# A change to a kernel

A Trainium2 kernel in raw Bass. Each change is traced through the code before it is run; then its result is given, and at the end why.

## The inputs

From the reference program:

~~~python
D_MODEL = 2048
BATCH = 1
SEQ = 256
DEPTH = 1
POOL_WIDTH = D_MODEL // 2
POOL_WINDOWS = (2, 4, 8, 16)
POOL_GROUP = POOL_WIDTH // len(POOL_WINDOWS)
LRU_WIDTH = D_MODEL // 2
LRU_HEADS = 8
LRU_HEAD_DIM = LRU_WIDTH // LRU_HEADS
CONV_WIDTH = 4
LRU_C = 8.0
MIX_WIDTH = POOL_WIDTH + LRU_WIDTH
IN_PROJ_WIDTH = POOL_WIDTH + 2 * LRU_WIDTH
PEER_HEADS = 8
PEER_N_KEYS = 128
PEER_N_EXPERTS = PEER_N_KEYS * PEER_N_KEYS
PEER_D_KEY = 256
PEER_HALF = PEER_D_KEY // 2
PEER_TOPK = 16
PEER_CHUNK = 128
EPS = 1e-6
CHUNK = 64
Q_BLOCK = 128
SB_HEADS = 8
SB_HEAD_DIM = 128
D_SB = SB_HEADS * SB_HEAD_DIM
D_CONV = D_MODEL // 2
CONV_WIDTH_2 = 31
D_FF = 4 * D_MODEL
IN_SPLITS = (D_SB, D_SB, D_SB, D_CONV, D_CONV, D_MODEL, D_MODEL)
D_IN = sum(IN_SPLITS)
_drawn_inputs = setup_inputs
def setup_inputs(seed=0):
    out = dict(first_inputs(seed))
    for name, value in second_inputs(seed + 1).items():
        if name != "x":
            out[name + "_2"] = value
    return out
def setup_inputs(seed=0):
    import zlib
    import numpy as np
    out = dict(_drawn_inputs(seed))
    spreads = {}
    factors = {'pool_b': 3.428,
     'gate_a_b': 22.026,
     'gate_x_b': 21.4,
     'g_pre_mix_2': 3.081,
     'g_conv_ln_2': 46.533,
     'b_conv_ln_2': 44.447,
     'g_post_mix_2': 10.321,
     'g_pre_mlp_2': 32.573,
     'g_post_mlp_2': 62.31,
     'b_in_2': 4.02,
     'b_dw_2': 5.443}
    for name, (base, spread) in spreads.items():
        noise = np.random.default_rng([zlib.crc32(name.encode()), seed]).standard_normal(out[name].shape)
        drawn = base * np.exp(spread * noise) if base else spread * noise
        out[name] = __import__('jax').numpy.asarray(drawn.astype(out[name].dtype))
    for name, factor in factors.items():
        out[name] = (out[name] * factor).astype(out[name].dtype)
    return out
~~~

## The kernel

This version passes the check below. Parts that the changes do not touch are left out, as marked.

~~~python
from contextlib import ExitStack
import concourse.bass as bass
from concourse import mybir
from concourse.alu_op_type import AluOpType as ALU
F32 = mybir.dt.float32
F32R = mybir.dt.float32r
U32 = mybir.dt.uint32
ACT = mybir.ActivationFunctionType
AX = mybir.AxisListType
T = 256
NRAW = 3
NW = 5
# ... lines 13 to 17 left out
COL0 = {}
NCOL = 0
for _n, _c in COLS:
    COL0[_n] = NCOL
    NCOL += _c
CI, CTRI, CONE, CIOTA, CRC, CEND = 0, 128, 256, 384, 512, 576
class Engine:
    def __init__(self, sem):
        self.sem, self.n, self.ops, self.waited = sem, 0, [], {}
    def wait(self, *tokens):
        for sem, value in tokens:
            if self.waited.get(sem.name, 0) < value:
                self.waited[sem.name] = value
                self.ops.append(lambda e, sem=sem, value=value: e.wait_ge(sem, value))
    def __call__(self, fn, *tokens):
# ... lines 33 to 35 left out
        self.ops.append(lambda e: fn(e).then_inc(sem, 1))
        return (self.sem, self.n)
    def dma(self, fn, sem, count, *tokens):
        self.wait(*tokens)
        self.ops.append(lambda e: fn(e).then_inc(sem, 16))
        return (sem, 16 * count)
# ... lines 42 to 44 left out
class Ring:
    def __init__(self, bufs):
        self.bufs, self.free, self.at = bufs, [[] for _ in bufs], -1
    def next(self):
        self.at = (self.at + 1) % len(self.bufs)
        return self.at
def build(nc, ins, out):
    ctx = ExitStack()
    with ctx:
        def sb(name, shape, dt=F32):
            return ctx.enter_context(nc.sbuf_tensor(name, shape, dt))
# ... lines 56 to 69 left out
        X = sb("X", [128, 16, T])
        zb = region(32768, "zb_mem",
                    [("ZB", [128, 16, 512], F32R)],
                    [("zb_pad0", [128, 16, T], F32), ("S1", [128, 8, T], F32), ("W1", [128, 8, T], F32)],
                    [("stage0", [128, 8, 16, 16], F32), ("stage1", [128, 8, 16, 16], F32),
                     ("oneA0", [128, 8, 128], F32), ("oneA1", [128, 8, 128], F32),
                     ("IJG", [128, 3, T], F32), ("TS", [128, 2, 128], F32), ("TP", [128, 2, 128], U32),
                     ("sel", [128, 3, 2, 128], F32)],
                    [("qkv", [128, 4, 3, T], F32), ("VT", [128, 4, T], F32), ("zs0", [128, 2, 384], F32),
                     ("zs1", [128, 2, 384], F32), ("sp0", [128, 2, 384], F32), ("sp1", [128, 2, 384], F32),
                     ("mask", [128, 384], F32), ("neg", [128, 384], F32)])
        ry = region(16384, "y_mem",
                    [("Y", [128, 16, T], F32)],
                    [("poolw", [128, 4, 2, 256], F32), ("gaw", [128, 8, 128], F32), ("gxw", [128, 8, 128], F32)],
                    [("y_pad1", [128, 8, T], F32), ("upa", [128, 2, 272], F32), ("upb", [128, 2, 272], F32)],
                    [("y_pad0", [128, 8, T], F32), ("keys", [128, 16, 128], F32)],
                    [("O", [128, 8, T], F32), ("CV", [128, 8, T], F32)])
        rr = region(39 * 1024, "rr_mem",
                    [("XC", [128, 8, T], F32), ("rg", [128, 8, T], F32), ("ig", [128, 8, T], F32),
                     ("gl", [128, 8, T], F32), ("XL0", [128, 260], F32), ("XL1", [128, 260], F32),
# ... lines 90 to 96 stand in the diff
                     ("cd0", [128, 16, 16], F32), ("cd1", [128, 16, 16], F32), ("tpa", [128, 2, 128], U32),
                     ("tpf", [128, 2, 128], F32), ("sm", [128, 4, 16], F32)],
                    [("rr_pad4", [128, 16, T], F32), ("oneB0", [128, 8, 128], F32), ("oneB1", [128, 8, 128], F32)],
                    [("U1", [128, 16, T], F32), ("U2", [128, 16, T], F32)],
                    [("SGS", [128, 16, T], F32), ("SGC", [128, 16, T], F32),
                     ("UC0", [128, 288], F32), ("UC1", [128, 288], F32), ("UC2", [128, 288], F32),
                     ("UC3", [128, 288], F32), ("UC4", [128, 288], F32)])
        con = sb("con", [128, CEND])
        col = sb("col", [128, NCOL])
# ... lines 106 to 112 stand in the diff
        tS = Ring([sb(f"tS{i}", [128, T]) for i in range(4)])
        tQ = Ring([sb(f"tQ{i}", [128, T]) for i in range(2)])
        GB = Ring([ctx.enter_context(nc.psum_tensor(f"G{i}", [128, 512], F32)) for i in range(4)])
        MB = Ring([ctx.enter_context(nc.psum_tensor(f"M{i}", [128, 512], F32)) for i in range(4)])
        scr = nc.dram_tensor("g_scratch", [8, 128, T * 16], F32, kind="Internal").ap()
        ident, tri, ones, iota = (con[:, c:c + 128] for c in (CI, CTRI, CONE, CIOTA))
        iota16 = con[:, CIOTA:CIOTA + 16]
        ZB, Y = zb["ZB"], ry["Y"]
        def C(name, i=0):
            return col[:, COL0[name] + i:COL0[name] + i + 1]
        PE, A, D, P = (Engine(sem(n)) for n in ("s_pe", "s_act", "s_dve", "s_pool"))
        SP = Engine(sem("s_sp"))
        s_raw = [sem(f"s_raw{i}") for i in range(NRAW)]
        s_in = {n: sem(f"s_{n}") for n in ("con", "col", "mask", "poolw", "gaw", "gxw", "keys")}
        s_x = [sem(f"s_x{i}") for i in range(4)]
        s_st = [sem("s_st0"), sem("s_st1")]
        s_gc, s_out = sem("s_gc"), sem("s_out")
        def tt(o, a, b, op):
            return lambda e: e.tensor_tensor(o, a, b, op)
# ... lines 132 to 135 left out
        def stt(o, a, s, b, op0, op1):
            return lambda e: e.scalar_tensor_tensor(out=o, in0=a, scalar=s, in1=b, op0=op0, op1=op1)
        def act(o, i, f, **k):
            return lambda e: e.activation(o, i, f, **k)
        def mm(o, l, r, start, stop):
            return lambda e: e.matmul(o, l, r, start=start, stop=stop, skip_group_check=True)
# ... lines 142 to 147 left out
        ld = {}
        xcut = (0, 2, 6, 11, 16)
        ldx = []
# ... lines 151 to 160 left out
        units = []
# ... lines 162 to 165 left out
        def unit2(w, m, Z, evac, order=((0, range(8)), (1, range(8))), kbase=0):
            hs = []
            for n, (kh, kks) in enumerate(order):
                hs.append((w[m, kbase + kh], Z, kh, list(kks), 0, n == 0, n == 1))
            unit(hs, evac)
        ready_a, ready_b = [[] for _ in range(16)], [[] for _ in range(16)]
        mm_half = {}
        w_tok = {}
        def prep(h):
# ... lines 175 to 177 left out
            src = halves[h][0]
            ld_tok = SP.dma(lambda e: e.dma_start(raw[r][:, :], src), s_raw[r], h // NRAW + 1,
                            *(w_tok[h - NRAW] if h >= NRAW else []))
            free = [mm_half[h - NW]] if h >= NW else []
            rw = raw[r][:, :].rearrange("p (k n) -> p k n", k=8)
            a = A(act(hi[w][:, :, :], rw, ACT.Copy), ld_tok, *free)
            c = pool_share(h // 2)
            toks = [a]
            if c < 8:
                toks.append(D(tt(lo[w][:, 0:8 - c, :], rw[:, 0:8 - c, :], hi[w][:, 0:8 - c, :].bitcast(F32), ALU.subtract), a))
            if c:
# ... lines 189 to 195 stand in the diff
            for h in range(a, b):
                _, Z, kh, kks, bk, start, stop = halves[h]
                if bk not in banks:
                    banks[bk] = GB.next()
                g = banks[bk]
                G = GB.bufs[g]
                PE.wait(*w_tok[h])
                if start:
                    PE.wait(*GB.free[g])
                ready = ready_a if Z is ZA else ready_b
                w = h % NW
                for n, kk in enumerate(kks):
                    k = 8 * kh + kk
                    PE.wait(*ready[k])
                    f = many(mm(G[:, 0:512], hi[w][:, kk, :], Z[:, k, :], start and n == 0, False),
                             mm(G[:, 0:256], lo[w][:, kk, :], Z[:, k, 0:256], False, stop and n == 7))
                    if n < 7:
# ... lines 213 to 218 stand in the diff
            i = tA.next()
            k = {} if scale is None else {"scale": scale}
            return i, A(act(tA.bufs[i][:, :], G[:, 256:512], ACT.Copy, **k), tok, *tA.free[i])
        def join(bank, i, a, dst, *tokens):
            G, g, tok = bank
            d = D(tt(dst, G[:, 0:256], tA.bufs[i][:, :], ALU.add), a, *tokens)
# ... lines 225 to 227 left out
        def join_s(bank, i, a):
            j = tS.next()
            return j, join(bank, i, a, tS.bufs[j][:, :], *tS.free[j])
        def split(Z, ready, k, src, scale, *tokens):
            if scale is None:
                a = A(act(Z[:, k, 0:256], src, ACT.Copy), *tokens)
                d = D(tt(Z[:, k, 256:512], src, Z[:, k, 0:256].bitcast(F32), ALU.subtract), a)
            else:
                a = A(act(Z[:, k, 0:256], src, ACT.Copy, scale=scale), *tokens)
                d = D(stt(Z[:, k, 256:512], src, scale, Z[:, k, 0:256].bitcast(F32), ALU.mult, ALU.subtract), a)
            ready[k] = [a, d]
            return d
        acc_free = [[], []]
        acc_tok = [None, None]
        def add_square(n, first, src, *tokens):
            if first:
                acc_tok[n] = A(act(acc[n][:, :], src, ACT.Square), *tokens, *acc_free[n])
                return acc_tok[n]
            q = tQ.next()
            t = A(act(tQ.bufs[q][:, :], src, ACT.Square), *tokens, *tQ.free[q])
            acc_tok[n] = P(tt(acc[n][:, :], acc[n][:, :], tQ.bufs[q][:, :], ALU.add), t, acc_tok[n])
            tQ.free[q] = [acc_tok[n]]
            return t
        def mean_of(src, *tokens):
            m = MB.next()
            t = PE(mm(MB.bufs[m][:, 0:256], ones, src, True, True), *tokens, *MB.free[m], ld["con"])
            return m, t
        def rstd(n, dst, count, *tokens):
            m, t = mean_of(acc[n][:, :], acc_tok[n])
            acc_free[n] = [t]
# ... lines 258 to 264 stand in the diff
        rtok = {}
        XC, rg, ig, gl, S1, W1 = (rr[n] if n in rr else zb[n] for n in ("XC", "rg", "ig", "gl", "S1", "W1"))
        XL = Ring([rr["XL0"], rr["XL1"]])
        UPr = Ring(UP)
        pad_tok = [P(lambda e, b=b: e.memset(b[:, 0:3], 0.0)) for b in (rr["XL0"], rr["XL1"])]
        upad = [P(lambda e, b=b: e.memset(b[:, :, 0:16], 0.0)) for b in UP]
        def start_x():
            for i in range(4):
                for k in range(xcut[i], xcut[i + 1]):
                    split(ZA, ready_a, k, X[:, k, :], C("g1", k), ldx[i], ld["col"])
# ... lines 275 to 281 left out
        def first_norm():
            rtok["R1"] = rstd(0, R1[:, :], 2048)
        at(post, 1, first_norm)
        hold[0] = 2
        sg_tok, xc_tok, gl_tok = {}, {}, {}
        def evac_lru_x(j):
            def ev(u, banks):
# ... lines 289 to 299 left out
                def gates():
                    m = MB.next()
                    M = MB.bufs[m]
# ... lines 303 to 311 left out
        def evac_gate(j):
            def ev(u, banks):
# ... lines 314 to 323 left out
        def evac_pool(g, mi):
            def ev(u, banks):
# ... lines 326 to 340 left out
        def pool_tail(g, x, b, toks, u):
            nonlocal up_busy
            src, t, w, n, bufs = b, toks, 1, 0, [upa, upb]
            while w < (2, 4, 8, 16)[g]:
                dst = bufs[n % 2]
                t = [D(tt(dst[:, :, 2 * w:272], src[:, :, 2 * w:272], src[:, :, w:272 - w], ALU.add), *t, *([sg_tok[7]] if up_busy == [sg_tok] else up_busy))]
                up_busy = []
                src, w, n = dst, 2 * w, n + 1
            dst = bufs[n % 2]
            rcg = con[:, CRC + 16 * g:CRC + 16 * g + 16].unsqueeze(1).broadcast_to([128, 2, 16])
            t1 = D(tt(dst[:, :, 16:32], src[:, :, 16:32], rcg, ALU.mult), *t, ld["con"])
# ... lines 352 to 355 left out
            def dense():
                nonlocal up_busy
                m = MB.next()
                M = MB.bufs[m]
# ... lines 360 to 366 left out
                for mi in range(2):
                    k = 2 * g + mi
                    s = tS.next()
                    S = tS.bufs[s]
# ... lines 371 to 405 left out
        def evac_wout(m):
            def ev(u, banks):
                i, a = low(banks[0])
                s, d = join_s(banks[0], i, a)
                b = tS.bufs[s]
                p = P(tt(X[:, m, :], b[:, :], X[:, m, :], ALU.add), d)
                tS.free[s] = [p]
                x_tok[m] = p
                add_square(0, m == 0, X[:, m, :], p)
                yield
                yield
                split(ZA, ready_a, m, X[:, m, :], C("g2", m), p, mm_half[2 * 24 - 1])
            return ev
        order = ((0, (6, 7, 4, 5, 2, 3, 0, 1)), (1, range(8)))
        for m in range(16):
            unit2(ins["w_out"], m, ZB, evac_wout(m), order)
        def norm2():
            rtok["R2"] = rstd(0, R2[:, :], 2048)
        at(post, 41, norm2)
        hold[40] = 42
        ld_keys = {}
# ... lines 427 to 433 stand in the diff
        QT = Ring([tS.bufs[0]])
        q_tok, q_buf, key_bank, key_tok = {}, {}, {}, {}
        NEG = -3.0e38
        zb_old = []
        def top16(jobs, width):
            rs = [mr.next() for _ in jobs]
            R = [mr.bufs[r][:, 0:width] for r in rs]
            d = [D(lambda e, v=v, src=src: e.max(v[:, 0:8], src), *toks) for src, v, i, toks in jobs]
            f = [D(lambda e, n=n, v=v, src=src: e.match_replace(R[n], v[:, 0:8], src, NEG), d[n], *mr.free[rs[n]])
                 for n, (src, v, i, toks) in enumerate(jobs)]
            for n, (src, v, i, toks) in enumerate(jobs):
                D(lambda e, i=i, v=v, src=src: e.max_index(i[:, 0:8], v[:, 0:8], src), d[n])
            g = [D(lambda e, n=n, v=v: e.max(v[:, 8:16], R[n]), f[n]) for n, (src, v, i, toks) in enumerate(jobs)]
            for n, (src, v, i, toks) in enumerate(jobs):
# ... lines 448 to 450 left out
        def evac_wq(h, half):
            def ev(u, banks):
# ... lines 453 to 458 left out
                def scores():
                    m = key_bank[h, half] = MB.next()
                    M = MB.bufs[m]
# ... lines 462 to 467 left out
                def route():
                    m = key_bank[h, half]
                    M = MB.bufs[m]
# ... lines 471 to 478 left out
        rk, ck = {}, {}
        def cand(h):
            jobs = []
            for t in range(2):
                c = cd.next()
                b = cd.bufs[c]
                v1 = Vk[:, t, h, 0, :].unsqueeze(2).broadcast_to([128, 16, 16])
                v2 = Vk[:, t, h, 1, :].unsqueeze(1).broadcast_to([128, 16, 16])
                p = P(tt(b[:, :, :], v1, v2, ALU.add), rk[h, 0], rk[h, 1], *cd.free[c])
                jobs.append((b[:, :, :].rearrange("p a b -> p (a b)"), TS[:, t, 16 * h:16 * h + 16],
                             TP[:, t, 16 * h:16 * h + 16], [p]))
            ck[h] = top16(jobs, 256)
            cd.free[0] = cd.free[1] = [ck[h]]
        for h in range(8):
            for half in range(2):
                unit2(ins["wq"], 2 * h + half, ZA, evac_wq(h, half))
        U0 = len(units)
        dec = {}
        def decode_a(t):
            a = P(lambda e: e.tensor_copy(If[:, t, :, :, :], Ik[:, t, :, :, :]), rk[7, 1])
            d = D(ts(rr["tpa"][:, t, :], TP[:, t, :], 4, ALU.logical_shift_right), ck[7])
            dec["pa", t] = D(lambda e: e.tensor_copy(sel[:, 0, t, :], rr["tpa"][:, t, :]), d)
            d = D(ts(rr["tpa"][:, t, :], TP[:, t, :], 15, ALU.bitwise_and), dec["pa", t])
# ... lines 502 to 605 stand in the diff
        def evac_u(jc, j):
            def ev(u, banks):
                i, a = low(banks[0])
                s, d = join_s(banks[0], i, a)
                b = tS.bufs[s]
                p = P(tt(b[:, :], b[:, :], R2[:, :], ALU.mult), d)
# ... lines 612 to 618 stand in the diff
                    a = A(act(b[:, :], b[:, :], ACT.Gelu_apprx_tanh), p)
# ... lines 620 to 640 stand in the diff
                b = tA.bufs[i]
                p = P(tt(b[:, :], b[:, :], X[:, m, :], ALU.add), a)
                d = join(banks[0], i, p, X[:, m, :])
                x_tok[m] = d
                yield
                if jc == 7:
                    add_square(0, m == 0, X[:, m, :], d)
                    p = A(act(X[:, m, :], X[:, m, :], ACT.Copy, scale=C("gf", m)), d)
                    add_square(1, m == 0, X[:, m, :], p)
                    x_tok[m] = p
                    yield
                    split(ZA, ready_a, m, X[:, m, :], C("gpm", m), p, last_zA[0])
            return ev
        last_zA = [None]
        def chunk_u(jc):
            s = len(units)
            for j in range(16):
                unit2(ins["pu"], 16 * jc + j, ZA, evac_u(jc, j))
            if jc == 7:
                at(pre, len(units), lambda: last_zA.__setitem__(0, mm_half[units[s + 15][1] - 1]))
            return s
        def chunk_v(jc):
# ... lines 663 to 677 stand in the diff
            split_a(0)
# ... lines 679 to 686 stand in the diff
            chunk_u(jc)
            chunk_v(jc)
        F0 = len(units)
        def norm_f():
            t = rstd(0, R3[:, :], 2048)
            rtok["RF"] = t
            m, t2 = mean_of(acc[1][:, :], acc_tok[1])
            acc_free[1] = [t2]
            j = tS.next()
            b = tS.bufs[j]
            p = P(tt(b[:, :], R3[:, :], R3[:, :], ALU.mult), t, *tS.free[j])
            d = D(tt(b[:, :], MB.bufs[m][:, 0:256], b[:, :], ALU.mult), p, t2)
            MB.free[m] = [d]
            a = A(act(b[:, :], b[:, :], ACT.Sqrt, scale=1.0 / 2048, bias=C("eps")), d)
# ... lines 701 to 712 stand in the diff
        zb_dead = {}
        def open_f():
            last = mm_half[units[F0 - 1][1] - 1]
            zb_dead[0] = last
            zb_dead["mask"] = A.dma(lambda e: e.dma_start(zb["mask"][:, :], ins["con"][:, CEND:CEND + 384]),
                                    s_in["mask"], 1, last)
            zb_dead["mask"] = A.dma(lambda e: e.dma_start(zb["neg"][:, :], ins["con"][:, CEND + 384:CEND + 768]),
                                    s_in["mask"], 2, last)
            for i in range(5):
                ucpad.append(P(lambda e, i=i: e.memset(rr[f"UC{i}"][:, 0:30], 0.0), gc["free"][0]))
        ucpad = []
        at(pre, F0, open_f)
# ... lines 725 to 727 left out
        def evac_glu_b(j):
            def ev(u, banks):
# ... lines 730 to 740 left out
        def evac_glu_a(j):
            def ev(u, banks):
# ... lines 743 to 771 left out
        def evac_qkv(h, w):
            def ev(u, banks):
# ... lines 774 to 789 left out
        def attention(h0):
# ... lines 791 to 800 left out
            for h in (h0, h0 + 1):
                m = MB.next()
                M = MB.bufs[m]
# ... lines 804 to 818 left out
            for h in (h0, h0 + 1):
                n = h - h0
                m = MB.next()
                M = MB.bufs[m]
# ... lines 823 to 832 left out
            M = MB.bufs[m]
# ... lines 834 to 847 left out
        def evac_sig(dst, n, bcol):
            def ev(u, banks):
# ... lines 850 to 855 left out
                a = A(act(dst[:, n, :], b[:, :], ACT.Sigmoid, bias=C("b_in", bcol)), p)
                tS.free[s] = [a]
                sg2[dst.name, n] = a
            return ev
# ... lines 860 to 865 left out
        FG = len(units)
        for n in range(16):
            unit2(ins["w_in2"], 40 + n, ZA, evac_sig(rr["SGS"], n, 40 + n))
            unit2(ins["w_in2"], 56 + n, ZA, evac_sig(rr["SGC"], n, 56 + n))
        for s in range(F0 + 2, FG + 14):
            at(post, s, lambda: conv_step(5))
# ... lines 872 to 880 stand in the diff
        def ln_sub():
            for j in range(8):
                p = P(tt(CV[:, j, :], CV[:, j, :], Rn[0][:, :], ALU.subtract), ln["mu"])
                add_square(0, j == 0, CV[:, j, :], p)
            ln["c"] = p
        def ln_rstd():
            ln["r"] = rstd(0, Rn[0][:, :], 1024, ln["c"])
        def ln_mul():
            ln["x"] = D(tt(CV[:, :, :], CV[:, :, :], Rn[0][:, :].unsqueeze(1).broadcast_to([128, 8, T]), ALU.mult), ln["r"])
        def ln_silu(j0):
            for j in range(j0, j0 + 4):
                a = A(act(CV[:, j, :], CV[:, j, :], ACT.Silu, scale=C("gcl", j), bias=C("bcl", j)), ln["x"])
                split(ZB, ready_b, 8 + j, CV[:, j, :], None, a, av_last[0])
        def o_split(j0):
# ... lines 895 to 906 stand in the diff
        merged = []
        def evac_merge(m):
            def ev(u, banks):
                s1, s2 = rr["SGS"], rr["SGC"]
                i, a = low(banks[0])
                s, d = join_s(banks[0], i, a)
                b = tS.bufs[s]
# ... lines 914 to 916 left out
                c = tS.bufs[r]
                yield
                p2 = P(tt(c[:, :], c[:, :], s2[:, m, :], ALU.mult), d, sg2["SGC", m])
                p = P(tt(b[:, :], b[:, :], c[:, :], ALU.add), p, p2)
                tS.free[r] = [p]
                merged[:] = [p]
                yield
                tS.free[s] = [split(ZA, ready_a, m, b[:, :], None, p, mm_half[units[H0 - 1][1] - 1])]
            return ev
        for m in range(16):
            unit([(ins["w_sc"][m, 0], ZB, 0, list(range(8)), 0, True, True),
                  (ins["w_sc"][m, 1], ZB, 1, list(range(8)), 1, True, True)], evac_merge(m))
        W0 = len(units)
        y_tok = {}
        def evac_wo(m):
            def ev(u, banks):
                i, a = low(banks[0])
                d = join(banks[0], i, a, Y[:, m, :], *ready_b[0], *ready_b[7], *ready_b[15])
                y_tok[m] = d
                add_square(0, m == 0, Y[:, m, :], d)
# ... lines 937 to 942 stand in the diff
                       ALU.mult), ld["col"])
        for m in range(16):
            unit2(ins["w_o"], m, ZA, evac_wo(m))
        M0 = len(units)
        def post_mix():
            r = rstd(0, R1[:, :], 2048, ln["x"])
            last = mm_half[units[M0 - 1][1] - 1]
            U1, U2 = rr["U1"], rr["U2"]
            hi_tok = {}
            def lows(n):
                k = slice(2 * n, 2 * n + 2)
                d = D(tt(ZA[:, k, 256:512], U2[:, k, :], ZA[:, k, 0:256].bitcast(F32), ALU.subtract), hi_tok[n])
                ready_a[2 * n] = ready_a[2 * n + 1] = [hi_tok[n], d]
            for n in range(8):
                k = slice(2 * n, 2 * n + 2)
                d = D(tt(U2[:, k, :], U2[:, k, :], R1[:, :].unsqueeze(1).broadcast_to([128, 2, T]), ALU.mult), r,
                      *u_tok[2 * n], *u_tok[2 * n + 1])
                t = (P if n % 2 else D)(tt(U2[:, k, :], U2[:, k, :], U1[:, k, :], ALU.add), d)
                hi_tok[n] = A(act(ZA[:, k, 0:256], U2[:, k, :], ACT.Copy), t, last)
                if n:
                    lows(n - 1)
# ... lines 964 to 975 stand in the diff
                    x_tok[m], y_tok[m] = p, t
            acc_tok[0] = D(lambda e: e.tensor_reduce(acc[0][:, :], Y[:, :, :].rearrange("p k t -> p t k"), AX.X, ALU.add),
                           t, *acc_free[0])
            for m in range(16):
                y_tok[m] = acc_tok[0]
# ... lines 981 to 988 stand in the diff
                s, d = join_s(banks[0], i, a)
                b = tS.bufs[s]
                p = P(tt(b[:, :], b[:, :], R3[:, :], ALU.mult), d, rtok["R3"])
                yield
                d = D(stt(b[:, :], b[:, :], 0.0, b[:, :], ALU.max, ALU.mult), p)
                yield
                before = [d_last[c - 1]] if c else [mm_half[units[W0 - 1][1] - 1]]
                tS.free[s] = [split(ZB, ready_b, j, b[:, :], None, d, *before)]
            return ev
        d_last = {}
        def evac_down(c, m):
            def ev(u, banks):
                i, a = low(banks[0])
                b = tA.bufs[i]
                if c:
                    a = P(tt(b[:, :], b[:, :], Y[:, m, :], ALU.add), a, y_tok[m])
                d = join(banks[0], i, a, Y[:, m, :], y_tok[m])
                y_tok[m] = d
# ... lines 1007 to 1010 left out
            return ev
        for c in range(4):
            for j in range(16):
                unit2(ins["w_up"], 16 * c + j, ZA, evac_up(c, j))
            s = len(units)
            for m in range(16):
                unit2(ins["w_down"], m, ZB, evac_down(c, m), kbase=2 * c)
            at(pre, len(units), lambda c=c, s=s: d_last.__setitem__(c, mm_half[units[s + 15][1] - 1]))
        def finish():
            r = rstd(0, R1[:, :], 2048)
            for n in range(8):
                k = slice(2 * n, 2 * n + 2)
                d = D(tt(Y[:, k, :], Y[:, k, :], R1[:, :].unsqueeze(1).broadcast_to([128, 2, T]), ALU.mult), r,
                      y_tok[2 * n], y_tok[2 * n + 1])
                t = (P if n % 3 == 1 else D)(tt(X[:, k, :], X[:, k, :], Y[:, k, :], ALU.add), d, x_tok[2 * n + 1])
                o = SP.dma(lambda e, k=k: e.dma_start(out[:, k, :], X[:, k, :]), s_out, n + 1, t)
            SP.wait(o)
        def prelude():
            start_x()
# ... lines 1030 to 1036 stand in the diff
            t = A(act(sp4[:, 0, :], lam, ACT.Abs), ld["col"])
            t = A(act(sp4[:, 0, :], sp4[:, 0, :], ACT.Exp, scale=-1.0), t)
            t = A(act(sp4[:, 0, :], sp4[:, 0, :], ACT.Ln, bias=1.0), t)
            t2 = D(ts(sp4[:, 1, :], lam, -1.0, ALU.mult, 0.0, ALU.max), ld["col"])
            t = D(tt(sp4[:, 1, :], sp4[:, 1, :], sp4[:, 0, :], ALU.add), t, t2)
            t = D(ts(sp4[:, 2, :], sp4[:, 1, :], 4.0, ALU.mult), t)
            ini['sp'] = D(ts(sp4[:, 1, :], sp4[:, 1, :], -8.0, ALU.mult), t)
        prelude()
        N = len(units)
        nxt = 3
        waiting = []
        for u in range(N + 1):
            if u:
                waiting.append((u - 1, banks))
            evs = []
            while waiting and hold.get(waiting[0][0], 0) <= u:
                w, b = waiting.pop(0)
                evs.append(units[w][2](u, b))
            for ev in evs[:-1]:
                for _ in ev:
                    pass
            ev = evs[-1] if evs else iter(())
# ... lines 1059 to 1100 left out
    before = (i[:, None] < i[None, :]).astype(f)
# ... lines 1102 to 1149 left out
~~~

## The check

Each version is built for the chip and then run in the instruction-level simulator with its race detector on. The run must end, and the outputs must be finite and agree with the reference within bounds. A version can fail by a data race, a semaphore race, a deadlock, NaN or inf, wrong values, a read of memory that it has not written, or a refusal by the build. The simulator fills memory that was never written with NaN and refuses most reads of bytes that still belong to an earlier tile. The race detector takes semaphore waits and drains, with what follows from them, as order. Queue order serves between TensorE's matmuls and transposes, except in the row-tile case below; on another engine it does not order a compute instruction's write after an earlier compute instruction's read, whatever the distance. It also counts as data races, when nothing orders them, two engines on one PSUM bank and 32-partition quadrant, reads included; two matmuls from different row tiles of one tiling mode into one bank and quadrant; and two Pool instructions in which different Q7 cores both read or both write the same 16 partitions, the cores being counted from each operand's start partition. A wait on an engine's compute instruction covers its earlier compute instructions. Most reads of SBUF or PSUM bytes last written under another tensor's name are refused, padding included.

## Change 1, to the kernel above

~~~diff
--- before.py
+++ after.py
@@ -90,7 +90,7 @@
                      ("UP0", [128, 2, 272], F32), ("UP1", [128, 2, 272], F32)],
                     [("rr_pad0", [128, 8, T], F32), ("sqx", [128, 16, T], F32)],
                     [("A1", [128, 16, T], F32), ("Gc", [128, T, 16], F32)],
-                    [("rr_pad1", [128, 16, T], F32), ("eq", [128, 8, 16, 16], F32), ("Vk", [128, 2, 8, 2, 16], F32),
+                    [("eq1", [128, 8, 16, 16], F32), ("rr_pad5", [128, 8, T], F32), ("eq0", [128, 8, 16, 16], F32), ("Vk", [128, 2, 8, 2, 16], F32),
                      ("Ik", [128, 2, 8, 2, 16], U32), ("If", [128, 2, 8, 2, 16], F32),
                      ("mr0", [128, 256], F32), ("mr1", [128, 256], F32)],
                     [("rr_pad2", [128, 16, T], F32), ("rr_pad3", [128, 16, T], F32),
@@ -106,7 +106,7 @@
         UP = [rr["UP0"], rr["UP1"]]
         upa, upb = ry["upa"], ry["upb"]
         sp4 = sb("sp4", [128, 3, 8])
-        gfm, gpp = sb("gfm", [128, 16]), sb("gpp", [128, 16])
+        gpp, warm = sb("gpp", [128, 16]), sb("warm", [128, 1])
         Rn = [sb(f"R{i}", [128, T]) for i in range(3)]
         acc = [sb(f"acc{i}", [128, T]) for i in range(2)]
         tA = Ring([sb(f"tA{i}", [128, T]) for i in range(3)])
@@ -189,7 +189,7 @@
                 toks.append(P(tt(lo[w][:, 8 - c:8, :], rw[:, 8 - c:8, :], hi[w][:, 8 - c:8, :].bitcast(F32), ALU.subtract), a))
             w_tok[h] = toks
         def pool_share(u):
-            return 4 if 42 <= u < U0 + 28 else 2
+            return 5 if 42 <= u < U0 + 4 else 4 if U0 + 4 <= u < U0 + 28 else 2
         def products(u):
             a, b, _ = units[u]
             banks = {}
@@ -213,6 +213,9 @@
                         PE.ops.append(f)
                     else:
                         mm_half[h] = PE(f)
+                if h == a:
+                    for fn in mid.get(u, []):
+                        fn()
             return [(GB.bufs[banks[k]], banks[k], mm_half[b - 1]) for k in sorted(banks)]
         def low(bank, scale=None):
             G, g, tok = bank
@@ -258,7 +261,7 @@
             a = A(act(dst, MB.bufs[m][:, 0:256], ACT.Sqrt, scale=1.0 / count, bias=C("eps")), t, *tokens)
             MB.free[m] = [a]
             return D(lambda e: e.reciprocal(dst, dst), a)
-        pre, post, hold = {}, {}, {}
+        pre, mid, post, hold = {}, {}, {}, {}
         def at(where, step, fn):
             where.setdefault(step, []).append(fn)
         R1, R2, R3 = Rn
@@ -427,7 +430,7 @@
         def load_keys():
             ld_keys[0] = A.dma(lambda e: e.dma_start(ry["keys"][:, :, :], ins["keys"]), s_in["keys"], 1, up_busy[0], sg_tok[7])
         at(post, 30, load_keys)
-        Vk, Ik, If, eq = rr["Vk"], rr["Ik"], rr["If"], rr["eq"]
+        Vk, Ik, If, eqs = rr["Vk"], rr["Ik"], rr["If"], Ring([rr["eq0"], rr["eq1"]])
         TS, TP, sel, sm, IJG = zb["TS"], zb["TP"], zb["sel"], rr["sm"], zb["IJG"]
         mr = Ring([rr["mr0"], rr["mr1"]])
         cd = Ring([rr["cd0"], rr["cd1"]])
@@ -502,104 +505,122 @@
             dec["pb", t] = D(lambda e: e.tensor_copy(sel[:, 1, t, :], rr["tpa"][:, t, :]), d)
             dec["if", t] = a
         def decode_b(t, half):
-            digit = sel[:, half, t, :].rearrange("p (h k) -> p h k", h=8)
+            q = eqs.next()
+            eq = eqs.bufs[q]
+            e3 = eq[:, :, :, :].rearrange("p h k a -> p (h k) a")
             io = iota16.unsqueeze(1).broadcast_to([128, 128, 16])
-            e3 = eq[:, :, :, :].rearrange("p h k a -> p (h k) a")
-            p = D(tt(e3, sel[:, half, t, :].unsqueeze(2).broadcast_to([128, 128, 16]), io, ALU.is_equal),
-                  dec["pb", t], *dec.get("eq", []))
-            for h in range(8):
-                p2 = P(tt(eq[:, h, :, :], eq[:, h, :, :],
-                          If[:, t, h, half, :].unsqueeze(1).broadcast_to([128, 16, 16]), ALU.mult), p, dec["if", t])
-            d = D(lambda e: e.tensor_reduce(rr["tpf"][:, half, :], e3, AX.X, ALU.add), p2)
-            dec["eq"] = [d]
-            dec["sel", t, half] = d
+            d = D(tt(e3, sel[:, half, t, :].unsqueeze(2).broadcast_to([128, 128, 16]), io, ALU.is_equal),
+                  dec["pb", t], *eqs.free[q])
+            def pick():
+                rows = If[:, t, :, half, :].unsqueeze(2).broadcast_to([128, 8, 16, 16])
+                dec["pick", t, half] = P(tt(eq[:, :, :, :], eq[:, :, :, :], rows, ALU.mult), d, dec["if", t])
+            def total():
+                dst = rr["tpf"][:, half, :]
+                dec["sel", t, half] = D(lambda e: e.tensor_reduce(dst, e3, AX.X, ALU.add), dec["pick", t, half],
+                                        *([dec["turned", 0, half]] if t else []))
+                eqs.free[q] = [dec["sel", t, half]]
             def turn():
                 m = MB.next()
                 M = MB.bufs[m]
-                t1 = PE(lambda e: e.transpose(M[:, 0:128], rr["tpf"][:, half, :], ident), d, *MB.free[m])
+                t1 = PE(lambda e: e.transpose(M[:, 0:128], rr["tpf"][:, half, :], ident), dec["sel", t, half], *MB.free[m])
                 a = A(act(IJG[:, half, 128 * t:128 * t + 128], M[:, 0:128], ACT.Copy), t1)
                 MB.free[m] = [a]
-                dec["eq"] = [d, t1]
+                dec["turned", t, half] = t1
                 dec["ijg", t, half] = a
-            return turn
+            return pick, total, turn
         def softmax(t):
             s3 = TS[:, t, :].rearrange("p (h k) -> p h k", h=8)
             g = sel[:, 2, t, :]
             g3 = g.rearrange("p (h k) -> p h k", h=8)
             d = D(tt(g3, s3, s3[:, :, 0:1].broadcast_to([128, 8, 16]), ALU.subtract), ck[7])
-            a = A(act(g, g, ACT.Exp), d)
-            d = D(lambda e: e.tensor_reduce(sm[:, t, 0:8], g3, AX.X, ALU.add), a)
-            d = D(lambda e: e.reciprocal(sm[:, t, 0:8], sm[:, t, 0:8]), d)
-            d = D(tt(g3, g3, sm[:, t, 0:8].unsqueeze(2).broadcast_to([128, 8, 16]), ALU.mult), d)
-            dec["g", t] = d
+            dec["e", t] = A(act(g, g, ACT.Exp), d)
+            def norm():
+                d = D(lambda e: e.tensor_reduce(sm[:, t, 0:8], g3, AX.X, ALU.add), dec["e", t])
+                d = D(lambda e: e.reciprocal(sm[:, t, 0:8], sm[:, t, 0:8]), d)
+                dec["g", t] = D(tt(g3, g3, sm[:, t, 0:8].unsqueeze(2).broadcast_to([128, 8, 16]), ALU.mult), d)
             def turn():
                 m = MB.next()
                 M = MB.bufs[m]
-                t1 = PE(lambda e: e.transpose(M[:, 0:128], g, ident), d, *MB.free[m])
+                t1 = PE(lambda e: e.transpose(M[:, 0:128], g, ident), dec["g", t], *MB.free[m])
                 a = A(act(IJG[:, 2, 128 * t:128 * t + 128], M[:, 0:128], ACT.Copy), t1)
                 MB.free[m] = [a]
                 dec["ijg", t, 2] = a
-            return turn
-        def sched_decode(t, u):
-            at(post, u, lambda: decode_a(t))
-            def b(half):
-                turn = decode_b(t, half)
-                at(post, u + 2 + half, turn)
-            at(post, u + 1, lambda: b(0))
-            at(post, u + 2, lambda: b(1))
-            def s():
-                turn = softmax(t)
-                at(post, u + 2, turn)
-            at(post, u + 1, s)
-        sched_decode(0, U0 + 4)
-        sched_decode(1, U0 + 6)
+            return norm, turn
+        def steps_b(t, half, u):
+            pick, total, turn = decode_b(t, half)
+            at(post, u + 1, pick)
+            at(post, u + 2, total)
+            at(post, u + 3, turn)
+        def steps_s(t, u):
+            norm, turn = softmax(t)
+            at(post, u + 1, norm)
+            at(post, u + 2, turn)
+        D0 = U0 + 4
+        at(post, D0, lambda: (decode_a(0), decode_a(1)))
+        for n, (t, half) in enumerate(((0, 0), (0, 1), (1, 0), (1, 1))):
+            w = D0 + (0, 1, 3, 4)[n]
+            at(post, w, lambda t=t, half=half, w=w: steps_b(t, half, w))
+        at(post, D0 + 1, lambda: steps_s(0, D0 + 1))
+        at(post, D0 + 2, lambda: steps_s(1, D0 + 2))
         stage = Ring([zb["stage0"], zb["stage1"]])
         oA, oB = Ring([zb["oneA0"], zb["oneA1"]]), Ring([rr["oneB0"], rr["oneB1"]])
         st_w = []
         st_count = [0, 0]
-        def spread(c0):
-            s = stage.next()
+        def one_hot(c):
+            need = [dec["ijg", c // 128, k] for k in range(3)]
+            a, b = oA.next(), oB.next()
+            OA, OB = oA.bufs[a], oB.bufs[b]
+            io = iota.unsqueeze(1).broadcast_to([128, 8, 128])
+            db = D(tt(OB[:, :, :], io, IJG[:, 1, c:c + 8].unsqueeze(2).broadcast_to([128, 8, 128]), ALU.is_equal),
+                   *need, dec["sel", 1, 0], *oB.free[b])
+            da = D(tt(OA[:, :, :], io, IJG[:, 0, c:c + 8].unsqueeze(2).broadcast_to([128, 8, 128]), ALU.is_equal),
+                   *oA.free[a])
+            gated = []
+            for n in range(4):
+                gated.append(A(act(OB[:, n, :], OB[:, n, :], ACT.Copy, scale=IJG[:, 2, c + n:c + n + 1]), db))
+            p = P(tt(OB[:, 4:8, :], OB[:, 4:8, :], IJG[:, 2, c + 4:c + 8].unsqueeze(2).broadcast_to([128, 4, 128]),
+                     ALU.mult), db)
+            oh[c] = (a, b, da, gated + [p] * 4)
+        oh = {}
+        def spread(c):
+            if c % 16 == 0:
+                stage.next()
+            s = stage.at
             S = stage.bufs[s]
-            for q in range(2):
-                c = c0 + 8 * q
-                need = [dec["ijg", c // 128, k] for k in range(3)]
-                a, b = oA.next(), oB.next()
-                OA, OB = oA.bufs[a], oB.bufs[b]
-                io = iota.unsqueeze(1).broadcast_to([128, 8, 128])
-                da = D(tt(OA[:, :, :], io, IJG[:, 0, c:c + 8].unsqueeze(2).broadcast_to([128, 8, 128]), ALU.is_equal),
-                       *need, *oA.free[a])
-                db = D(tt(OB[:, :, :], io, IJG[:, 1, c:c + 8].unsqueeze(2).broadcast_to([128, 8, 128]), ALU.is_equal),
-                       *dec["eq"], *oB.free[b])
-                gated = []
+            a, b, da, gated = oh[c]
+            for v in range(2):
+                m = MB.next()
+                M = MB.bufs[m]
                 for n in range(4):
-                    gated.append(A(act(OB[:, n, :], OB[:, n, :], ACT.Copy, scale=IJG[:, 2, c + n:c + n + 1]), db))
-                p = P(tt(OB[:, 4:8, :], OB[:, 4:8, :], IJG[:, 2, c + 4:c + 8].unsqueeze(2).broadcast_to([128, 4, 128]),
-                         ALU.mult), db)
-                for v in range(2):
-                    m = MB.next()
-                    M = MB.bufs[m]
-                    for n in range(4):
-                        k = 4 * v + n
-                        t = PE(mm(M[:, 128 * n:128 * n + 128], OA[:, k, :], OB[:, k, :], True, True),
-                               da, gated[k] if k < 4 else p, *(MB.free[m] if n == 0 else []))
-                    src = M[:, :].rearrange("p (c k j) -> p k c j", c=4, k=8)
-                    w = 8 * q + 4 * v
-                    e = A(act(S[:, :, w:w + 4, :], src, ACT.Copy), t, *stage.free[s])
-                    MB.free[m] = [e]
-                oA.free[a], oB.free[b] = [t], [t]
-            st_count[s] += 1
-            dst = scr[:, :, 16 * c0:16 * c0 + 256].rearrange("k p n -> p k n")
-            w = A.dma(lambda e: e.dma_start(dst, S[:, :, :, :].rearrange("p k c j -> p k (c j)")), s_st[s], st_count[s], e)
-            stage.free[s] = [w]
-            st_w.append(w)
+                    k = 4 * v + n
+                    t = PE(mm(M[:, 128 * n:128 * n + 128], oA.bufs[a][:, k, :], oB.bufs[b][:, k, :], True, True),
+                           da, gated[k], *(MB.free[m] if n == 0 else []))
+                w = c % 16 + 4 * v
+                e = A(act(S[:, :, w:w + 4, :], M[:, :].rearrange("p (c k j) -> p k c j", c=4, k=8), ACT.Copy),
+                      t, *stage.free[s])
+                MB.free[m] = [e]
+            oA.free[a], oB.free[b] = [t], [t]
+            if c % 16 == 8:
+                st_count[s] += 1
+                dst = scr[:, :, 16 * (c - 8):16 * (c - 8) + 256].rearrange("k p n -> p k n")
+                w = A.dma(lambda e: e.dma_start(dst, S[:, :, :, :].rearrange("p k c j -> p k (c j)")), s_st[s],
+                          st_count[s], e)
+                stage.free[s] = [w]
+                st_w.append(w)
+        G0 = U0 + 11
         for n in range(16):
-            at(post, U0 + 10 + n, lambda n=n: spread(16 * n))
+            if n == 0:
+                at(post, G0 - 1, lambda: (one_hot(0), one_hot(8)))
+            at(mid, G0 + n, lambda n=n: spread(16 * n))
+            at(post, G0 + n, lambda n=n: spread(16 * n + 8))
+            if n < 15:
+                at(post, G0 + n, lambda n=n: (one_hot(16 * n + 16), one_hot(16 * n + 24)))
         Gc = rr["Gc"]
         gc = {"n": 0, "free": []}
         def load_g(jc):
             gc["n"] += 1
             gc[jc] = SP_G.dma(lambda e: e.dma_start(Gc[:, :, :].rearrange("p c j -> p (c j)"), scr[jc]), s_gc, gc["n"],
-                              *st_w[-2:], *gc["free"], *dec["eq"], *oB.free[0], *oB.free[1])
+                              *st_w[-2:], *gc["free"], *oB.free[0], *oB.free[1])
         SP_G = A
         A1 = rr["A1"]
         a_tok = {}
@@ -612,7 +633,7 @@
                 yield
                 if jc < 2:
                     dst = (Y if jc == 0 else A1)[:, j, :]
-                    old = list(key_tok.values()) if jc == 0 else [dec["g", 1], ck[7]]
+                    old = list(key_tok.values()) if jc == 0 else [*eqs.free[1]]
                     a_tok[jc, j] = A(act(dst, b[:, :], ACT.Gelu_apprx_tanh), p, *old)
                     tS.free[s] = [a_tok[jc, j]]
                 else:
@@ -620,21 +641,32 @@
                     p = P(tt(b[:, :], b[:, :], Gc[:, :, j], ALU.mult), a, gc[jc])
                     gc["free"] = [p]
                     yield
-                    tS.free[s] = [split(ZB, ready_b, j, b[:, :], None, p, v_last[jc - 1])]
-            return ev
-        def gate_a(jc, j):
+                    tS.free[s] = [split(ZB, ready_b, j, b[:, :], None, p, v_last[jc - 1][j // 8])]
+            return ev
+        def gate_a(jc, j0):
             B = Y if jc == 0 else A1
-            p = P(tt(B[:, j, :], B[:, j, :], Gc[:, :, j], ALU.mult), a_tok[jc, j], gc[jc])
-            a_tok[jc, j] = p
+            k = slice(j0, j0 + 4)
+            p = P(tt(B[:, k, :], B[:, k, :], Gc[:, :, k].rearrange("p c j -> p j c"), ALU.mult),
+                  *[a_tok[jc, j] for j in range(j0, j0 + 4)], gc[jc])
+            for j in range(j0, j0 + 4):
+                a_tok[jc, j] = p
             gc["free"] = [p]
         def split_a(jc):
             B = Y if jc == 0 else A1
-            for j in range(16):
-                split(ZB, ready_b, j, B[:, j, :], None, a_tok[jc, j],
-                      *([v_last[jc - 1]] if jc else [st_w[-1], st_w[-2], PE_last[0]]))
+            hi_tok = {}
+            def lows(n):
+                k = slice(2 * n, 2 * n + 2)
+                d = D(tt(ZB[:, k, 256:512], B[:, k, :], ZB[:, k, 0:256].bitcast(F32), ALU.subtract), hi_tok[n])
+                ready_b[2 * n] = ready_b[2 * n + 1] = [hi_tok[n], d]
+            for n in range(8):
+                k = slice(2 * n, 2 * n + 2)
+                hi_tok[n] = A(act(ZB[:, k, 0:256], B[:, k, :], ACT.Copy), a_tok[jc, 2 * n], a_tok[jc, 2 * n + 1],
+                              *([v_last[jc - 1][n // 4]] if jc else [st_w[-1], st_w[-2], PE_last[0]]))
+                if n:
+                    lows(n - 1)
+            lows(7)
         v_last = {}
         PE_last = [None]
-        gf_tok = D(tt(gfm[:, :], col[:, COL0["gf"]:COL0["gf"] + 16], col[:, COL0["gpm"]:COL0["gpm"] + 16], ALU.mult), ld["col"])
         def evac_v(jc, m):
             def ev(u, banks):
                 i, a = low(banks[0])
@@ -663,15 +695,15 @@
             s = len(units)
             for m in range(16):
                 unit2(ins["pv"], m, ZB, evac_v(jc, m), kbase=2 * jc)
-            at(pre, len(units), lambda: v_last.__setitem__(jc, mm_half[units[s + 15][1] - 1]))
+            at(pre, len(units), lambda: v_last.__setitem__(jc, [mm_half[units[s + 15][0]], mm_half[units[s + 15][0] + 1]]))
             if jc >= 1 and jc < 7:
                 at(post, s + 1, lambda: load_g(jc + 1))
             return s
         chunk_u(0)
         u1 = chunk_u(1)
-        at(post, U0 + 26, lambda: load_g(0))
-        for j in range(16):
-            at(post, U0 + 28 + j // 5, lambda j=j: gate_a(0, j))
+        at(post, U0 + 27, lambda: load_g(0))
+        for n in range(4):
+            at(post, U0 + 29 + n // 2, lambda n=n: gate_a(0, 4 * n))
         v0 = len(units)
         def before_v0():
             PE_last[0] = oA.free[oA.at][0]
@@ -679,8 +711,8 @@
         at(pre, v0, before_v0)
         chunk_v(0)
         at(post, v0, lambda: load_g(1))
-        for j in range(16):
-            at(post, v0 + 4 + j // 2, lambda j=j: gate_a(1, j))
+        for n in range(4):
+            at(post, v0 + 4 + 2 * n, lambda n=n: gate_a(1, 4 * n))
         at(pre, v0 + 16, lambda: split_a(1))
         chunk_v(1)
         for jc in range(2, 8):
@@ -701,12 +733,12 @@
             d = D(lambda e: e.reciprocal(b[:, :], b[:, :]), a)
             rtok["RC"] = P(tt(R2[:, :], b[:, :], R3[:, :], ALU.mult), d)
             tS.free[j] = [rtok["RC"]]
-        at(post, F0 + 1, norm_f)
-        hold[F0] = F0 + 2
+        at(post, F0 + 2, norm_f)
+        hold[F0] = F0 + 3
         def scale_x(m):
             x_tok[m] = P(tt(X[:, m, :], X[:, m, :], R3[:, :], ALU.mult), x_tok[m], *ready_a[m])
         for m in range(16):
-            at(post, F0 + 3 + m, lambda m=m: scale_x(m))
+            at(post, F0 + 4 + m, lambda m=m: scale_x(m))
         qkv, VT, O, CV = zb["qkv"], zb["VT"], ry["O"], ry["CV"]
         zsr, spr = Ring([zb["zs0"], zb["zs1"]]), Ring([zb["sp0"], zb["sp1"]])
         UC = Ring([rr[f"UC{i}"] for i in range(5)])
@@ -872,9 +904,10 @@
         at(post, FG + 14, lambda: conv_step(1000))
         ln = {}
         SQ8 = None
-        def ln_mean():
+        def ln_sum():
             ln["s"] = D(lambda e: e.tensor_reduce(Rn[0][:, :], CV[:, :, :].rearrange("p k t -> p t k"), AX.X, ALU.add),
                         *conv_tok.values())
+        def ln_mean():
             m, t = mean_of(Rn[0][:, :], ln["s"])
             ln["mu"] = D(ts(Rn[0][:, :], MB.bufs[m][:, 0:256], 1.0 / 1024, ALU.mult), t)
             MB.free[m] = [ln["mu"]]
@@ -895,12 +928,13 @@
             for j in range(j0, j0 + 4):
                 split(ZB, ready_b, j, O[:, j, :], None, o_tok[j], av_last[0], o_tok[7])
         at(pre, FG, lambda: acc_free[0].extend(sg.free[0]) or acc_free[1].extend(sg.free[1]))
-        at(post, FG + 15, ln_mean)
-        at(post, FG + 16, ln_sub)
-        at(post, FG + 18, ln_rstd)
-        at(post, FG + 19, ln_mul)
-        at(post, FG + 21, lambda: ln_silu(0))
-        at(post, FG + 22, lambda: ln_silu(4))
+        at(post, FG + 15, ln_sum)
+        at(post, FG + 16, ln_mean)
+        at(post, FG + 17, ln_sub)
+        at(post, FG + 21, ln_rstd)
+        at(post, FG + 22, ln_mul)
+        at(post, FG + 24, lambda: ln_silu(0))
+        at(post, FG + 25, lambda: ln_silu(4))
         at(post, FG + 10, lambda: o_split(0))
         at(post, FG + 11, lambda: o_split(4))
         H0 = len(units)
@@ -937,6 +971,7 @@
                 yield
                 u_tok[m] = [A(act(rr["U1"][:, m, :], X[:, m, :], ACT.Copy, scale=C("gpmlp", m)), x_tok[m], *merged),
                             A(act(rr["U2"][:, m, :], Y[:, m, :], ACT.Copy, scale=gpp[:, m:m + 1]), d, gpp_tok)]
+                y_tok[m] = A(act(Y[:, m, :], Y[:, m, :], ACT.Copy, scale=C("gpost", m)), d)
             return ev
         u_tok = {}
         gpp_tok = D(tt(gpp[:, :], col[:, COL0["gpost"]:COL0["gpost"] + 16], col[:, COL0["gpmlp"]:COL0["gpmlp"] + 16],
@@ -964,12 +999,14 @@
             lows(7)
             rtok["R1"] = r
         at(pre, M0, post_mix)
+        def warm_sqrt():
+            A(act(warm[:, :], gpp[:, 0:1], ACT.Sqrt, scale=0.0), gpp_tok)
+        at(post, M0 - 3, warm_sqrt)
         def norm_mlp_a():
             for n in range(4):
                 k = slice(4 * n, 4 * n + 4)
-                for m in range(4 * n, 4 * n + 4):
-                    d = D(stt(Y[:, m, :], Y[:, m, :], C("gpost", m), R1[:, :], ALU.mult, ALU.mult), rtok["R1"], y_tok[m],
-                          *u_tok[m])
+                d = D(tt(Y[:, k, :], Y[:, k, :], R1[:, :].unsqueeze(1).broadcast_to([128, 4, T]), ALU.mult), rtok["R1"],
+                      y_tok[4 * n + 3])
                 p = P(tt(X[:, k, :], X[:, k, :], Y[:, k, :], ALU.add), d, *u_tok[4 * n + 3], x_tok[4 * n + 3])
                 t = A(act(Y[:, k, :], X[:, k, :], ACT.Square), p)
                 for m in range(4 * n, 4 * n + 4):
@@ -981,8 +1018,8 @@
         def norm_mlp_b():
             rtok["R3"] = rstd(0, R3[:, :], 2048, x_tok[15])
         at(post, M0, norm_mlp_a)
-        at(post, M0 + 2, norm_mlp_b)
-        hold[M0] = M0 + 3
+        at(post, M0 + 3, norm_mlp_b)
+        hold[M0] = M0 + 4
         def evac_up(c, j):
             def ev(u, banks):
                 i, a = low(banks[0])
@@ -1030,7 +1067,7 @@
             sqx = rr["sqx"]
             for i in range(4):
                 k = slice(xcut[i], xcut[i + 1])
-                t = A(act(sqx[:, k, :], X[:, k, :], ACT.Square), ldx[i])
+                t = P(tt(sqx[:, k, :], X[:, k, :], X[:, k, :], ALU.mult), ldx[i])
             ini['sqx'] = acc_tok[0] = D(lambda e: e.tensor_reduce(acc[0][:, :], sqx[:, :, :].rearrange("p k t -> p t k"),
                                                                   AX.X, ALU.add), t)
             lam = col[:, COL0["lam"]:COL0["lam"] + 8]
~~~

### Trace

**Step 1. The hunks, in order.**
- rr rows: `eq` becomes `eq1` (bytes 0-8192), `rr_pad5` (8192-16384) and `eq0` (16384-24576). Vk and the rest still start at 24576.
- `gfm` goes; `warm` [128,1] comes.
- `pool_share`: 5, then 4, then 2.
- `products` calls `mid` functions after a unit's first half; a dict `mid` is added.
- `eqs` ring; `decode_b`, `softmax`, their schedule, `one_hot`/`spread` and `load_g` waits are rewritten.
- `evac_u`: `old` and `v_last[jc-1][j // 8]`.
- `gate_a` takes four j; `split_a` takes pairs; `gf_tok` goes.
- `v_last` holds two tokens. load_g(0) and the gates move.
- `norm_f`, `hold[F0]` and `scale_x` move one later.
- `ln_mean` is split and the ln steps move.
- `evac_wo` scales Y in place; `warm_sqrt`; `norm_mlp_a` multiplies four k at once; `norm_mlp_b` and `hold[M0]` move.
- prelude squares run on Pool.

**Step 2. rr bytes.** eq1 8192, pad 8192 and eq0 8192 end at 24576, the old end of eq. Vk, Ik and If (2048 each), mr0 and mr1 (1024 each) end at 32768. oneB0/oneB1 lie at 16384-24576, over eq0 only. A1 is at 0-16384, over eq1 and pad. Gc is at 16384-32768. Nothing grows.

**Step 3. pool_share 5.** In `prep`, D takes lo rows 0:3 and Pool rows 3:8, both waiting on `a`. The slices are disjoint and complete, and both tokens go into `w_tok`.

**Step 4. Decode order, with D0 = U0+4.** Is each dict entry set before its use? decode_a(0) and decode_a(1) are registered first at D0, then steps_b(0,0).
- (0,0): compare D0, pick D0+1, total D0+2, turn D0+3.
- (0,1): D0+1, +2, +3, +4.
- (1,0): D0+3, +4, +5, +6.
- (1,1): D0+4, +5, +6, +7.

(1,0) takes slot 0, whose `eqs.free[0]` was set at D0+2. (1,1) takes slot 1, freed at D0+3. Tpf is rewritten for t=1 only after `dec["turned", 0, half]`, set at D0+3 and D0+4, before the totals at D0+5 and D0+6.

**Step 5. The pick operand.** `If[:, t, :, half, :].unsqueeze(2)` has free steps 32, 0, 1 with counts 8, 16, 16. That is three free dimensions, and the layout has `s3s3d3_tt`. The eq operand is contiguous, and both are in SBUF, so Pool may take them. The values equal the eight former per-h products. The pick waits on `d` and `dec["if", t]`.

**Step 6. One-hots.** one_hot(0) runs at post U0+10 and needs ijg(0,0..2), set by U0+8, and `dec["sel", 1, 0]`, set at U0+9. That token covers the last use of eq0: the total itself waits for Pool's pick. Slots: one_hot(0) takes 0 and one_hot(8) takes 1. At G0 = U0+11, spread(0) runs in `mid` and spread(8) in post, then one_hot(16) and one_hot(24), registered after spread(8); their `free` holds the new PE tokens. In the middle, one_hot(128) at G0+7 needs ijg(1,·); its last turn is at U0+11. The last, spread(248), is at U0+26. `da` lists no `need`, but follows `db` on D, whose wait stands ahead of it. The A and Pool multiplications wait on db and touch rows 0-3 and 4-7.

**Step 7. Staging.** For c%16 = 0 the columns are 0 and 4; for 8 they are 8 and 12; so all 16 are written. The DMA starts at 16*(c-8), count 256. Each stage is rewritten only after `stage.free[s]`, so one DMA at a time is in flight on each s_st semaphore. This satisfies the Trainium skill's DMA page, which asks for a semaphore per in-flight slot. After 8 uses each, `st_w[-2:]` names both final counts.

**Step 8. The mid hook.** Could PE block for ever between two halves? spread's PE waits name one_hot work emitted in the previous step's post, and its MB waits name evacuations already emitted. Every token refers to an instruction emitted earlier, so no cycle can form. The M bank differs from the G bank whose group is open, so `has_written` bits of the group are not cleared.

**Step 9. Gc over If and Vk.** load_g no longer waits on `dec["eq"]`. Who covers pick(1,1), which reads If on Pool? load_g waits `oB.free`, a PE token; that PE matmul waited `da`; D's sel(1,1) is earlier than `da` and waited for the pick. The chain is whole, and mr and Vk readers are older still.

**Step 10. A1 over eq1.** `old = [*eqs.free[1]]` is read from U0+17 on and holds sel(1,1), set at U0+10. The sel token covers the pick and the compare, and nothing in decode sits in pad5.

**Step 11. Gates and split_a.** gate_a(0) at U0+29 and +30 follows load_g(0) at U0+27 and the chunk 0 evacuations. load_g(1) at v0 = U0+32 waits for the last gate. gate_a(1) at v0+4..v0+10 precedes split_a(1) at v0+16. `Gc[:, :, k]` rearranged has steps 1 and 16, shape [4,256], like B's slice. In split_a, n=0..3 write k 0-7 after the first half of the last v unit, which reads k 0-7; n=4..7 use the second. `unit2` uses the default order there, and chunk_v's pre entry is registered before split_a(1). For jc=0, PE_last covers IJG readers on D, A and Pool through `da`, gated and `p`.

**Step 12. Holds.** hold[M0] = M0+4: units M0..M0+3 take four G banks. products(M0+3) takes the bank of M0-1, evacuated at step M0. At M0+4 the held evacuations stand in the loop before the left-out lines where the products are. F0 holds one fewer. R3 is set at post M0+3, before its reader. conv_step is left out; it is now called once before any evacuation, which its printed callers do not decide.

**Step 13. ln steps.** ln_sum waits conv_tok, drained at FG+14. The mean on PE waits ln["s"], and D overwrites Rn[0] after `t`. Rstd waits ln["c"]; silu at FG+24 and +25 is before H0 = FG+32.

**Step 14. evac_wo.** A squares raw Y, A writes U2 from raw Y, then A scales Y in place, waiting only on `d`. Is the write ordered after A's reads? By the check's words, queue order alone does not do so on A. Yet evac_v prints the same sequence, Square of X then in-place Copy with wait `d`, in the version stated to pass. Each element is read by the in-order queue before it is written, so the values hold. The danger remains a residual one; the printed wait list does not close it. norm_mlp_a waits `y_tok[4n+3]`, an A token later than every u_tok up to it, so D's overwrite is safe; the value is Y·gpost·R1 as before.

**Step 15. The rest.** warm is write-only; gpp was written under gpp_tok, and sqrt(0) is finite. sqx on Pool: each chunk waits its ldx, and D waits the last Pool token, which covers the earlier ones. Uses of `gfm` in left-out lines cannot be seen.

**Step 16. Weighing.** No value, slot or count disagrees. The riskiest new access is the in-place scaling of Y after two A reads; its closest support is the accepted evac_v sequence. For the reused memory, `dec["sel", 1, 0]` and `*eqs.free[1]` close the overlaps. The forecast is a pass, with a data race as the remaining risk.

Verdict before the run: it passes the check (chance of passing: 80 in 100).

### Result

The version passed the check.

## Why change 1 passed

A near version failed with a data race:

~~~text
RaceCondition: Single-core race (core 0)
READ(eq0) without proper synchronization with prior op WRITE(eq0) which is DVE instruction #580, but this READ is only synchronized with DVE instructions through #577.
Prior Instruction I-10904 : DVE TensorTensor out=[dt.float32@eq0_set:[[2048, 128], [1, 2048]]] in=[dt.float32@sel_set+128:[[768, 128], [1, 128], [0, 16]], dt.float32@con_set+384:[[576, 128], [0, 128], [1, 16]]] op=AluOpType.is_equal  update:S[s_dve]++1
Current Instruction I-10906 : DVE TensorReduce wait:S[s_pool]>=249 out=[dt.float32@tpf_set:[[256, 128], [1, 128]]] in=[dt.float32@eq0_set:[[2048, 128], [16, 128], [1, 16]]] op=AluOpType.add axis=AxisListType.X  update:S[s_dve]++1
~~~

From that version to this one:

~~~diff
--- before.py
+++ after.py
@@ -559,5 +559,6 @@
         at(post, D0, lambda: (decode_a(0), decode_a(1)))
         for n, (t, half) in enumerate(((0, 0), (0, 1), (1, 0), (1, 1))):
-            at(post, D0 + 1 + n, lambda t=t, half=half, n=n: steps_b(t, half, D0 + 1 + n))
+            w = D0 + (0, 1, 3, 4)[n]
+            at(post, w, lambda t=t, half=half, w=w: steps_b(t, half, w))
         at(post, D0 + 1, lambda: steps_s(0, D0 + 1))
         at(post, D0 + 2, lambda: steps_s(1, D0 + 2))
~~~

The easiest break is the reuse of `eq0`. Decode (1,0) takes slot 0 again, and its compare waits only on `dec["pb", t]` and `*eqs.free[q]`, a list read when the compare is emitted. `w = D0 + (0, 1, 3, 4)[n]` puts `total` of (0,0) at D0+2 and the compare of (1,0) at D0+3. The list therefore holds the total's token, and the total itself waited for the pick. Slot 1 goes the same way: total at D0+3, compare at D0+4.

The near version used `D0 + 1 + n`. Total (0,0) and steps_b (1,0) then both fell at D0+3. steps_b was registered when the schedule was built, the total only while D0+1 ran, and `at` appends. The compare came first with an empty `eqs.free[0]`, and the total read `eq0` after it.

The message names this pair: I-10904 compares `sel_set+128`, which is `sel[:, 0, 1, :]`, and I-10906 reduces `eq0` into the first half of tpf, with only a Pool wait.

The rule comes from the message and the check: a DVE read needs a wait covering the earlier DVE write, or an explicit drain between them. The Trainium skill also says that the DRAIN after every DVE op does not make such a read safe. Here even perfect ordering would sum the wrong one-hots (not run).

The trace in hindsight. The forecast was right. Step 4 decided it: it dates total (0,0) at D0+2 and total (0,1) at D0+3, each one step before its slot is taken again, and the recount agrees. Steps 4, 6 and 11 use registration order within a step, but no step notes that a callback added while the schedule runs comes after those added beforehand, which is what broke the near version; in this schedule no total shares a step with the reuse of its slot. 

Step 14 rested on the likeness to `evac_v`, and the printed waits do not order the in-place Copy after the reads of Y; lines of `Engine.__call__` are left out. The result settles that the checker accepts it, not the chip. Steps 12 and 15 leaned on left-out lines for the products, `conv_step` and `gfm`; the pass settles them for the checker.

To carry over. When a change puts buffers in a ring whose free list is read at emission, list for each slot the step of the last reader and of the next writer. If both fall at one step, compare when each callback was registered, since one added while the schedule runs comes after those added beforehand.
